# A change to a kernel

A Trainium2 kernel in Tile. Each change is traced through the code before it is run; then its result is given, and at the end why.

## The reference

~~~python
import jax, jax.numpy as jnp
from jax import lax
import numpy as np
D_MODEL = 2048
BATCH = 1
SEQ = 256
DEPTH = 1
N_MIXERS = 2
EXPAND = 2
BRANCH_WIDTH = EXPAND * D_MODEL
SC_WIDTH = 3
LRU_CONV_WIDTH = 4
LRU_HEAD_DIM = 256
LRU_HEADS = BRANCH_WIDTH // LRU_HEAD_DIM
RGLRU_C = 8.0
N_CONV_LAYERS = (DEPTH + 1) // N_MIXERS
N_LRU_LAYERS = DEPTH // N_MIXERS
EPS = 1e-6
kernel_name = "hybrid_shortconv_rglru_adaln"
def rmsnorm(x, g):
    xf = x.astype(jnp.float32)
    y = xf * lax.rsqrt(jnp.mean(xf * xf, axis=-1, keepdims=True) + EPS)
    return (y * g.astype(jnp.float32)).astype(x.dtype)
def adaln(h, c, w, b):
    mod = jnp.einsum('bd,df->bf', jax.nn.silu(c), w) + b
    shift, scale, gate = jnp.split(mod, 3, axis=-1)
    h = h * (1.0 + scale[:, None, :]) + shift[:, None, :]
    return h, gate
def causal_depthwise_conv(u, w):
    width, e = w.shape
    rhs = w[:, None, :].astype(u.dtype)
    return lax.conv_general_dilated(
        u, rhs, window_strides=(1,), padding=[(width - 1, 0)],
        dimension_numbers=('NWC', 'WIO', 'NWC'), feature_group_count=e)
def short_conv_mixer(h, w_in, conv_w, w_out):
    proj = jnp.einsum('bsd,de->bse', h, w_in)
    b_gate, c_gate, v, g = jnp.split(proj, 4, axis=-1)
    u = causal_depthwise_conv(c_gate * v, conv_w)
    y = b_gate * u * jax.nn.silu(g)
    return jnp.einsum('bse,ed->bsd', y, w_out)
def _linear_recurrence_combine(left, right):
    a_l, b_l = left
    a_r, b_r = right
    return a_l * a_r, a_r * b_l + b_r
def rglru_mixer(h, w_in, conv_w, conv_b, w_a, b_a, w_x, b_x, lam, w_out):
    proj = jnp.einsum('bsd,de->bse', h, w_in)
    v, g = jnp.split(proj, 2, axis=-1)
    v = causal_depthwise_conv(v, conv_w) + conv_b
    bsz, seq, e = v.shape
    n_heads, head_dim = w_a.shape[0], w_a.shape[1]
    vh = v.reshape(bsz, seq, n_heads, head_dim)
    r = jax.nn.sigmoid(jnp.einsum('bshi,hij->bshj', vh, w_a) + b_a).reshape(bsz, seq, e)
    i = jax.nn.sigmoid(jnp.einsum('bshi,hij->bshj', vh, w_x) + b_x).reshape(bsz, seq, e)
    log_a = -RGLRU_C * r.astype(jnp.float32) * jax.nn.softplus(-lam.astype(jnp.float32))
    a = jnp.exp(log_a)
    norm_mult = jnp.sqrt(-jnp.expm1(2.0 * log_a))
    b = norm_mult * (i * v).astype(jnp.float32)
    _, hs = lax.associative_scan(_linear_recurrence_combine, (a, b), axis=1)
    y = hs.astype(h.dtype) * jax.nn.silu(g)
    return jnp.einsum('bse,ed->bsd', y, w_out)
def setup_inputs(seed: int = 0) -> dict:
    key = jax.random.key(seed)
    ks = jax.random.split(key, 24)
    D, E, H, Dh = D_MODEL, BRANCH_WIDTH, LRU_HEADS, LRU_HEAD_DIM
    nA, nB = N_CONV_LAYERS, N_LRU_LAYERS
    f32 = jnp.float32
    n = lambda k, shape, s: jax.random.normal(k, shape, f32) * s
    x = jax.random.normal(ks[0], (BATCH, SEQ, D), f32)
    c = jax.random.normal(ks[1], (BATCH, D), f32)
    norm_g = 1.0 + n(ks[2], (DEPTH, D), 0.02)
    ada_w = n(ks[3], (DEPTH, D, 3 * D), 0.5 * D ** -0.5)
    ada_b = n(ks[4], (DEPTH, 3 * D), 0.02)
    sc_w_in = n(ks[5], (nA, D, 4 * E), D ** -0.5)
    sc_conv_w = n(ks[6], (nA, SC_WIDTH, E), SC_WIDTH ** -0.5)
    sc_w_out = n(ks[7], (nA, E, D), E ** -0.5)
    lru_w_in = n(ks[8], (nB, D, 2 * E), D ** -0.5)
    lru_conv_w = n(ks[9], (nB, LRU_CONV_WIDTH, E), LRU_CONV_WIDTH ** -0.5)
    lru_conv_b = n(ks[10], (nB, E), 0.02)
    lru_w_a = n(ks[11], (nB, H, Dh, Dh), Dh ** -0.5)
    lru_b_a = n(ks[12], (nB, H, Dh), 0.02)
    lru_w_x = n(ks[13], (nB, H, Dh, Dh), Dh ** -0.5)
    lru_b_x = n(ks[14], (nB, H, Dh), 0.02)
    a_pow_c = jax.random.uniform(ks[15], (nB, E), f32, minval=0.9, maxval=0.999)
    a0 = a_pow_c ** (1.0 / RGLRU_C)
    lru_lambda = jnp.log(a0) - jnp.log1p(-a0)
    lru_w_out = n(ks[16], (nB, E, D), E ** -0.5)
    final_g = 1.0 + n(ks[17], (D,), 0.02)
    return {
        "x": x, "c": c, "norm_g": norm_g, "ada_w": ada_w, "ada_b": ada_b,
        "sc_w_in": sc_w_in, "sc_conv_w": sc_conv_w, "sc_w_out": sc_w_out,
        "lru_w_in": lru_w_in, "lru_conv_w": lru_conv_w, "lru_conv_b": lru_conv_b,
        "lru_w_a": lru_w_a, "lru_b_a": lru_b_a, "lru_w_x": lru_w_x, "lru_b_x": lru_b_x,
        "lru_lambda": lru_lambda, "lru_w_out": lru_w_out, "final_g": final_g,
    }
def reference(x, c, norm_g, ada_w, ada_b, sc_w_in, sc_conv_w, sc_w_out,
              lru_w_in, lru_conv_w, lru_conv_b, lru_w_a, lru_b_a, lru_w_x, lru_b_x,
              lru_lambda, lru_w_out, final_g):
    for layer in range(DEPTH):
        j = layer // N_MIXERS
        h = rmsnorm(x, norm_g[layer])
        h, gate = adaln(h, c, ada_w[layer], ada_b[layer])
        if layer % N_MIXERS == 0:
            y = short_conv_mixer(h, sc_w_in[j], sc_conv_w[j], sc_w_out[j])
        else:
            y = rglru_mixer(h, lru_w_in[j], lru_conv_w[j], lru_conv_b[j],
                            lru_w_a[j], lru_b_a[j], lru_w_x[j], lru_b_x[j],
                            lru_lambda[j], lru_w_out[j])
        x = x + gate[:, None, :] * y
    return rmsnorm(x, final_g)
_drawn_inputs = setup_inputs
def setup_inputs(seed=0):
    import zlib
    import numpy as np
    out = dict(_drawn_inputs(seed))
    spreads = {}
    factors = {'norm_g': 5.944, 'ada_b': 2.767, 'final_g': 2.829}
    for name, (base, spread) in spreads.items():
        noise = np.random.default_rng([zlib.crc32(name.encode()), seed]).standard_normal(out[name].shape)
        drawn = base * np.exp(spread * noise) if base else spread * noise
        out[name] = __import__('jax').numpy.asarray(drawn.astype(out[name].dtype))
    for name, factor in factors.items():
        out[name] = (out[name] * factor).astype(out[name].dtype)
    return out
~~~

## The kernel

This version passes the check below.

~~~python
from contextlib import ExitStack
import concourse.bass as bass
import concourse.tile as tile
from concourse import mybir
from concourse._compat import with_exitstack
from concourse.masks import make_identity
F32 = mybir.dt.float32
F32R = mybir.dt.float32r
AF = mybir.ActivationFunctionType
ALU = mybir.AluOpType
P = 128
D = 2048
E = 4096
T = 256
KT = D // P
NCT = E // P
TT = T // P
EPS = 1e-6
NS = 12
HALF = 6
GROUPS = [2, 2, 3, 4, 5]
SLOT = 2048
@with_exitstack
def short_conv_layer(ctx: ExitStack, tc: tile.TileContext, x, c, norm_g, ada_w, ada_b, w_in, conv_w, w_out, final_g, out):
    nc = tc.nc
    PSUM = bass.MemoryType.PSUM
    const = ctx.enter_context(tc.tile_pool(name="const", bufs=1))
    wpool = ctx.enter_context(tc.tile_pool(name="wpool", bufs=3))
    psum = ctx.enter_context(tc.tile_pool(name="psum", bufs=6, space=PSUM))
    hpool = ctx.enter_context(tc.tile_pool(name="hpool", bufs=1, side="right"))
    rows1 = const.tile([80, P], F32, tag="rows1", name="rows1")
    rows2 = const.tile([96, P], F32, tag="rows2", name="rows2")
    nc.sync.dma_start(rows1[0:16, :], c.rearrange("o (k p) -> (o k) p", p=P))
    nc.sync.dma_start(rows1[16:32, :], norm_g.rearrange("o (k p) -> (o k) p", p=P))
    nc.sync.dma_start(rows1[32:80, :], ada_b.rearrange("o (k p) -> (o k) p", p=P))
    nc.sync.dma_start(rows2[:, :], conv_w.rearrange("w (k p) -> (w k) p", p=P))
    xt = []
    for t in range(TT):
        xx = wpool.tile([P, SLOT], F32, tag="raw", name=f"x{t}", bufs=5)
        nc.sync.dma_start(xx, x[t * P : (t + 1) * P, :])
        xt.append(xx)
    ident = const.tile([P, P], F32, tag="ident", name="ident")
    make_identity(nc, ident)
    ones = const.tile([P, P], F32, tag="ones", name="ones")
    nc.vector.memset(ones, 1.0)
    eps_t = const.tile([P, 1], F32, tag="eps", name="eps_t")
    nc.vector.memset(eps_t, EPS)
    ssq = const.tile([P, TT], F32, tag="ssq", name="ssq")
    rstd = const.tile([P, TT], F32, tag="rstd", name="rstd")
    for t in range(TT):
        junk = wpool.tile([P, SLOT], F32, tag="raw", name=f"junk{t}", bufs=5)
        nc.scalar.activation(junk, xt[t], AF.Square, accum_out=ssq[:, t : t + 1])
    nc.scalar.activation(rstd, ssq, AF.Sqrt, bias=eps_t, scale=1.0 / D)
    nc.vector.reciprocal(rstd, rstd)
    for t in range(TT):
        nc.vector.tensor_scalar_mul(xt[t], xt[t], rstd[:, t : t + 1])
    vec = const.tile([P, 80], F32, tag="vec", name="vec")
    cw = const.tile([P, 96], F32, tag="cw", name="cw")
    for rows, n, dst in ((rows1, 80, vec), (rows2, 96, cw)):
        tp = psum.tile([P, 512], F32, tag="sm", name="tp_v", bufs=2)
        nc.tensor.transpose(tp[:, :n], rows[:n, :], ident[:n, :n])
        nc.vector.tensor_copy(dst, tp[:, :n])
    sc_ = const.tile([P, KT], F32, tag="silu", name="silu_c")
    nc.scalar.activation(sc_, vec[:, 0:16], AF.Silu)
    gT = vec[:, 16:32]
    b_shift = vec[:, 32:48]
    b_scale = vec[:, 48:64]
    shift = const.tile([P, KT], F32, tag="shift", name="shift")
    scale = const.tile([P, KT], F32, tag="scale", name="scale")
    hT = hpool.tile([P, KT, 2 * T], F32R, tag="big", name="hT")
    n_split = [0]
    def split(raw, n, pool_share=0):
        hi = wpool.tile([P, SLOT], F32R, tag="hi", name="hi")
        lo = wpool.tile([P, SLOT], F32R, tag="lo", name="lo")
        n_split[0] += 1
        eng = nc.gpsimd if pool_share and n_split[0] % pool_share == 0 else nc.vector
        nc.scalar.copy(hi[:, :n], raw[:, :n])
        eng.tensor_tensor(out=lo[:, :n], in0=raw[:, :n], in1=hi[:, :n].bitcast(F32), op=ALU.subtract)
        return hi, lo
    def mm_in(dst, wh, wl, k, first, last, whole_first):
        hh = hT[:, k, 0:T]
        hl = hT[:, k, T : 2 * T]
        nc.tensor.matmul(dst, wh, hh, start=first and whole_first, stop=False, skip_group_check=True)
        nc.tensor.matmul(dst, wh, hl, start=False, stop=False, skip_group_check=True)
        nc.tensor.matmul(dst, wl, hh, start=False, stop=last, skip_group_check=True)
    def conv(ct, u, cv):
        nc.scalar.activation(u, cv, AF.Copy, scale=cw[:, 64 + ct : 65 + ct])
        nc.vector.scalar_tensor_tensor(
            out=u[:, 1:T], in0=cv[:, 0 : T - 1], scalar=cw[:, 32 + ct : 33 + ct], in1=u[:, 1:T], op0=ALU.mult, op1=ALU.add
        )
        nc.vector.scalar_tensor_tensor(
            out=u[:, 2:T], in0=cv[:, 0 : T - 2], scalar=cw[:, ct : ct + 1], in1=u[:, 2:T], op0=ALU.mult, op1=ALU.add
        )
    accp = tc.alloc_tile_pool(name="accp", bufs=1, side="right")
    acc = accp.tile([P, 4, NS, T], F32, tag="acc", name="acc")
    adap = tc.alloc_tile_pool(name="adap", bufs=2)
    k0 = 0
    for g, nk in enumerate(GROUPS):
        w = nk * P
        kk = {2: 8, 3: 4, 4: 4, 5: 2}[nk]
        gv = adap.tile([P, 2, 5 * P], F32, tag="gv", name="gv")
        for part in range(2):
            col = part * D + k0 * P
            for j in range(0, KT, kk):
                at = adap.tile([P, SLOT], F32, tag="at", name="at", bufs=3)
                at3 = at[:, : kk * w].rearrange("p (k f) -> p k f", k=kk)
                nc.sync.dma_start(at3, ada_w[0, j * P : (j + kk) * P, col : col + w].rearrange("(k p) f -> p k f", p=P))
                for i in range(kk):
                    s = sc_[:, j + i : j + i + 1]
                    if j + i == 0:
                        nc.vector.tensor_scalar_mul(gv[:, part, :w], at3[:, i, :], s)
                    else:
                        nc.vector.scalar_tensor_tensor(
                            out=gv[:, part, :w], in0=at3[:, i, :], scalar=s, in1=gv[:, part, :w], op0=ALU.mult, op1=ALU.add
                        )
        ps = psum.tile([P, 512], F32, tag="sm", name="ps_g", bufs=2)
        for part in range(2):
            for i in range(nk):
                j = part * nk + i
                nc.tensor.matmul(ps[:, j : j + 1], gv[:, part, i * P : (i + 1) * P], ones[:, 0:1], start=True, stop=True)
        ks = slice(k0, k0 + nk)
        nc.vector.tensor_tensor(out=shift[:, ks], in0=ps[:, 0:nk], in1=b_shift[:, ks], op=ALU.add)
        nc.vector.tensor_tensor(out=scale[:, ks], in0=ps[:, nk : 2 * nk], in1=b_scale[:, ks], op=ALU.add)
        nc.vector.scalar_tensor_tensor(
            out=scale[:, ks], in0=scale[:, ks], scalar=1.0, in1=gT[:, ks], op0=ALU.add, op1=ALU.mult
        )
        for k in range(k0, k0 + nk):
            tp = psum.tile([P, 512], F32, tag="sm", name="tp_h", bufs=2)
            for t in range(TT):
                nc.tensor.transpose(tp[:, t * P : (t + 1) * P], xt[t][:, k * P : (k + 1) * P], ident)
            hf = const.tile([P, T], F32, tag="hf", name="hf", bufs=2)
            nc.vector.tensor_scalar(
                out=hf, in0=tp[:, :T], scalar1=scale[:, k : k + 1], scalar2=shift[:, k : k + 1], op0=ALU.mult, op1=ALU.add
            )
            nc.scalar.copy(hT[:, k, 0:T], hf)
            nc.vector.tensor_tensor(out=hT[:, k, T : 2 * T], in0=hf, in1=hT[:, k, 0:T].bitcast(F32), op=ALU.subtract)
        for half in range(NS // HALF):
            for q in (1, 2, 3, 0):
                col = q * E + half * HALF * P
                banks = [psum.tile([P, 512], F32, tag="mm", name="mm_s") for _ in range(HALF // 2)]
                for s0 in range(0, nk, 2):
                    sk = min(2, nk - s0)
                    n = sk * HALF * P
                    raw = wpool.tile([P, SLOT], F32, tag="raw", name="raw", bufs=5)
                    r = (k0 + s0) * P
                    nc.sync.dma_start(
                        raw[:, :n].rearrange("p (k f) -> p k f", k=sk),
                        w_in[0, r : r + sk * P, col : col + HALF * P].rearrange("(k p) f -> p k f", p=P),
                    )
                    hi, lo = split(raw, n, 3)
                    for i in range(sk):
                        for m in range(HALF):
                            o = (i * HALF + m) * P
                            dst = banks[m // 2][:, (m % 2) * T : (m % 2 + 1) * T]
                            mm_in(dst, hi[:, o : o + P], lo[:, o : o + P], k0 + s0 + i, s0 + i == 0, s0 + i == nk - 1, m % 2 == 0)
                for b in range(HALF // 2):
                    a = acc[:, q, half * HALF + 2 * b : half * HALF + 2 * b + 2, :].rearrange("p a t -> p (a t)")
                    if g == 0:
                        nc.scalar.copy(a, banks[b])
                    else:
                        nc.vector.tensor_tensor(out=a, in0=banks[b], in1=a, op=ALU.add)
        k0 += nk
    adap.release()
    ysp = ctx.enter_context(tc.tile_pool(name="ysp", bufs=1))
    ys = ysp.tile([P, NS, 2, T], F32R, tag="ys", name="ys")
    for ct in range(0, NS, 2):
        cq, vq, gq, bq = (acc[:, q, ct : ct + 2, :] for q in (1, 2, 3, 0))
        nc.gpsimd.tensor_tensor(out=cq, in0=cq, in1=vq, op=ALU.mult)
        nc.scalar.activation(gq, gq, AF.Silu)
        for j in range(2):
            conv(ct + j, vq[:, j, :], cq[:, j, :])
        nc.gpsimd.tensor_tensor(out=gq, in0=gq, in1=bq, op=ALU.mult)
        nc.vector.tensor_tensor(out=vq, in0=vq, in1=gq, op=ALU.mult)
        nc.scalar.copy(ys[:, ct : ct + 2, 0, :], vq)
        nc.vector.tensor_tensor(
            out=ys[:, ct : ct + 2, 1, :], in0=vq, in1=ys[:, ct : ct + 2, 0, :].bitcast(F32), op=ALU.subtract
        )
    accp.release()
    yrp = ctx.enter_context(tc.tile_pool(name="yrp", bufs=1, side="right"))
    tmp = ctx.enter_context(tc.tile_pool(name="tmp", bufs=1))
    yr = yrp.tile([P, NCT - NS, 2, T], F32R, tag="yr", name="yr")
    gate = yrp.tile([P, D], F32, tag="gate", name="gate")
    nc.sync.dma_start(gate, ada_b[0:1, 2 * D : 3 * D].partition_broadcast(P))
    gate_todo = [(dc, j) for dc in range(4) for j in range(0, KT, 4)]
    gacc = [None]
    def gate_piece():
        if not gate_todo:
            return
        dc, j = gate_todo.pop(0)
        at = wpool.tile([P, SLOT], F32, tag="raw", name="at_g", bufs=5)
        at3 = at.rearrange("p (k f) -> p k f", k=4)
        col = 2 * D + dc * 512
        nc.sync.dma_start(at3, ada_w[0, j * P : (j + 4) * P, col : col + 512].rearrange("(k p) f -> p k f", p=P))
        if j == 0:
            gacc[0] = tmp.tile([P, 512], F32, tag="gacc", name="gacc")
        ga = gacc[0]
        for i in range(4):
            s = sc_[:, j + i : j + i + 1]
            if j + i == 0:
                nc.vector.tensor_scalar_mul(ga, at3[:, i, :], s)
            else:
                nc.vector.scalar_tensor_tensor(out=ga, in0=at3[:, i, :], scalar=s, in1=ga, op0=ALU.mult, op1=ALU.add)
        if j + 4 == KT:
            ps = psum.tile([P, 512], F32, tag="sm", name="ps_gate", bufs=2)
            nc.tensor.matmul(ps, ones, ga, start=True, stop=True)
            gd = gate[:, dc * 512 : (dc + 1) * 512]
            nc.vector.tensor_tensor(out=gd, in0=ps, in1=gd, op=ALU.add)
    KP = 8
    n_piece = 0
    for ct in range(NS, NCT, 2):
        got = {}
        for q in (1, 2, 3, 0):
            bank = psum.tile([P, 512], F32, tag="mm", name="mm_b")
            col = q * E + ct * P
            for kp in range(0, KT, KP):
                raw = wpool.tile([P, SLOT], F32, tag="raw", name="raw", bufs=5)
                nc.sync.dma_start(
                    raw.rearrange("p (k f) -> p k f", k=KP),
                    w_in[0, kp * P : (kp + KP) * P, col : col + 2 * P].rearrange("(k p) f -> p k f", p=P),
                )
                hi, lo = split(raw, SLOT)
                for m in range(2):
                    for i in range(KP):
                        o = (i * 2 + m) * P
                        mm_in(bank[:, m * T : (m + 1) * T], hi[:, o : o + P], lo[:, o : o + P], kp + i, kp + i == 0, kp + i == KT - 1, m == 0)
                n_piece += 1
                if n_piece % 4 == 2:
                    gate_piece()
            if q == 1:
                cv = tmp.tile([P, 2 * T], F32, tag="cv", name="cv", bufs=2)
                nc.scalar.copy(cv, bank)
            elif q == 2:
                nc.vector.tensor_tensor(out=cv, in0=bank, in1=cv, op=ALU.mult)
                u = tmp.tile([P, 2, T], F32, tag="u", name="u")
                for j in range(2):
                    conv(ct + j, u[:, j, :], cv[:, j * T : (j + 1) * T])
            elif q == 3:
                sg = tmp.tile([P, 2, T], F32, tag="sg", name="sg")
                nc.scalar.activation(sg, bank.rearrange("p (a t) -> p a t", a=2), AF.Silu)
                nc.gpsimd.tensor_tensor(out=u, in0=u, in1=sg, op=ALU.mult)
            else:
                y0 = ct - NS
                nc.vector.tensor_tensor(out=u, in0=bank.rearrange("p (a t) -> p a t", a=2), in1=u, op=ALU.mult)
                nc.scalar.copy(yr[:, y0 : y0 + 2, 0, :], u)
                nc.vector.tensor_tensor(
                    out=yr[:, y0 : y0 + 2, 1, :], in0=u, in1=yr[:, y0 : y0 + 2, 0, :].bitcast(F32), op=ALU.subtract
                )
    while gate_todo:
        gate_piece()
    big = hpool.tile([P, 4, D], F32, tag="big", name="big")
    fg = big[:, 2, :]
    for t in range(TT):
        nc.sync.dma_start(big[:, t, :], x[t * P : (t + 1) * P, :])
    nc.sync.dma_start(fg, final_g.rearrange("(o d) -> o d", o=1).partition_broadcast(P))
    fsq = const.tile([P, TT, 4], F32, tag="fsq", name="fsq")
    EP = 4
    for dc in range(4):
        dcs = slice(dc * 512, (dc + 1) * 512)
        po = [psum.tile([P, 512], F32, tag="mm", name="mm_o") for _ in range(TT)]
        for ep in range(0, NCT, EP):
            raw = wpool.tile([P, SLOT], F32, tag="raw", name="raw", bufs=5)
            nc.sync.dma_start(
                raw.rearrange("p (k f) -> p k f", k=EP),
                w_out[0, ep * P : (ep + EP) * P, dcs].rearrange("(k p) f -> p k f", p=P),
            )
            hi, lo = split(raw, SLOT)
            for t in range(TT):
                for i in range(EP):
                    ct = ep + i
                    y = ys[:, ct] if ct < NS else yr[:, ct - NS]
                    yh = y[:, 0, t * P : (t + 1) * P]
                    yl = y[:, 1, t * P : (t + 1) * P]
                    o = slice(i * 512, (i + 1) * 512)
                    nc.tensor.matmul(po[t], yh, hi[:, o], start=ct == 0, stop=False)
                    nc.tensor.matmul(po[t], yh, lo[:, o], start=False, stop=False)
                    nc.tensor.matmul(po[t], yl, hi[:, o], start=False, stop=ct == NCT - 1)
        for t in range(TT):
            r = big[:, t, dcs]
            pr = big[:, 3, (dc % 2) * 1024 + t * 512 : (dc % 2) * 1024 + (t + 1) * 512]
            nc.vector.tensor_tensor(out=pr, in0=po[t], in1=gate[:, dcs], op=ALU.mult)
            nc.vector.tensor_tensor(out=r, in0=r, in1=pr, op=ALU.add)
            nc.scalar.activation(pr, r, AF.Square, accum_out=fsq[:, t, dc : dc + 1])
    for t in range(TT):
        fs = const.tile([P, 1], F32, tag="fs", name="fs", bufs=2)
        nc.vector.reduce_sum(fs, fsq[:, t, :], axis=mybir.AxisListType.X)
        nc.scalar.activation(fs, fs, AF.Sqrt, bias=eps_t, scale=1.0 / D)
        nc.vector.reciprocal(fs, fs)
        for dh in range(2):
            dd = slice(dh * 1024, (dh + 1) * 1024)
            nc.vector.scalar_tensor_tensor(
                out=big[:, t, dd], in0=big[:, t, dd], scalar=fs, in1=fg[:, dd], op0=ALU.mult, op1=ALU.mult
            )
            nc.sync.dma_start(out[t * P : (t + 1) * P, dd], big[:, t, dd])
_INS = ["x", "c", "norm_g", "ada_w", "ada_b", "sc_w_in", "sc_conv_w", "sc_w_out", "final_g"]
def kernel(**inputs):
    import numpy as _np
    import concourse.bacc as _bacc
    from concourse.bass_utils import run_bass_kernel_spmd as _run
    nc = _bacc.Bacc("TRN2", target_bir_lowering=False, num_devices=1)
    arrays, args = {}, []
    for name in _INS:
        a = _np.ascontiguousarray(inputs[name])
        if name in ("x", "sc_conv_w"):
            a = a.reshape(a.shape[1:])
        arrays[f"in_{name}_dram"] = a
        args.append(nc.dram_tensor(f"in_{name}_dram", a.shape, mybir.dt.from_np(a.dtype), kind="ExternalInput").ap())
    args.append(nc.dram_tensor("out_0_dram", (T, D), F32, kind="ExternalOutput").ap())
    with tile.TileContext(nc) as tc:
        short_conv_layer(tc, *args)
    r = _run(nc, [arrays], core_ids=[0])
    return r.results[0]["out_0_dram"].reshape(1, T, D)
~~~

## The check

Each version is built for the chip and then run in the instruction-level simulator with its race detector on. The run must end, and the outputs must be finite and agree with the reference within bounds. A version can fail by a data race, a semaphore race, a deadlock, NaN or inf, wrong values, a read of memory that it has not written, or a refusal by the build. The simulator fills memory that was never written with NaN and refuses most reads of bytes that still belong to an earlier tile. Tile gives a tile its slot at its first write; tiles of one tag take their slots in the order in which the code first writes them, while other ready work may be reordered; a deadlock over slots is found when the kernel is built. The race detector takes semaphore waits and drains, with what follows from them, as order. Queue order serves between TensorE's matmuls and transposes, except in the row-tile case below; on another engine it does not order a compute instruction's write after an earlier compute instruction's read, whatever the distance. It also counts as data races, when nothing orders them, two engines on one PSUM bank and 32-partition quadrant, reads included; two matmuls from different row tiles of one tiling mode into one bank and quadrant; and two Pool instructions in which different Q7 cores both read or both write the same 16 partitions, the cores being counted from each operand's start partition. A wait on an engine's compute instruction covers its earlier compute instructions. Most reads of SBUF or PSUM bytes last written under another tensor's name are refused, padding included.

## Change 1, to the kernel above

~~~diff
--- before.py
+++ after.py
@@ -16,10 +16,39 @@
 NCT = E // P
 TT = T // P
 EPS = 1e-6
-NS = 12
-HALF = 6
-GROUPS = [2, 2, 3, 4, 5]
+CHUNKS = [6, 5, 5]
+NS = sum(CHUNKS)
+ADA = [1, 1, 2, 2, 2, 2, 2, 2, 2]
 SLOT = 2048
+ASLOT = 1024
+QUARTERS = (1, 2, 3, 0)
+def plan():
+    rate = 0.34e6
+    steps, done, ready = [], {}, []
+    load, pe, group = 8.0, 0.0, 0
+    parts = [(ch, q) for ch in range(len(CHUNKS)) for q in QUARTERS]
+    def ada():
+        nonlocal load, group
+        steps.append(("ada", group))
+        load += ADA[group] * 2 * D * P * 4 / rate + 0.3
+        ready.extend([load + 4.0] * ADA[group])
+        group += 1
+    ada()
+    while any(done.get(p, 0) < KT for p in parts):
+        for p in parts:
+            lo = done.get(p, 0)
+            if lo == KT:
+                continue
+            while group < len(ADA) and (len(ready) <= lo or load + ADA[group] * 2 * D * P * 4 / rate < pe - 4.0):
+                ada()
+            pe = max(pe, ready[lo])
+            hi = sum(r <= pe for r in ready)
+            n = (hi - lo) * CHUNKS[p[0]]
+            steps.append(("mm", *p, lo, hi))
+            done[p] = hi
+            load += n * P * P * 4 / rate
+            pe = max(pe, load + 3.0 - n * 0.2) + n * 0.328
+    return steps
 @with_exitstack
 def short_conv_layer(ctx: ExitStack, tc: tile.TileContext, x, c, norm_g, ada_w, ada_b, w_in, conv_w, w_out, final_g, out):
     nc = tc.nc
@@ -28,61 +57,76 @@
     wpool = ctx.enter_context(tc.tile_pool(name="wpool", bufs=3))
     psum = ctx.enter_context(tc.tile_pool(name="psum", bufs=6, space=PSUM))
     hpool = ctx.enter_context(tc.tile_pool(name="hpool", bufs=1, side="right"))
+    def raw_tile(name):
+        return wpool.tile([P, SLOT], F32, tag="raw", name=name, bufs=3)
     rows1 = const.tile([80, P], F32, tag="rows1", name="rows1")
     rows2 = const.tile([96, P], F32, tag="rows2", name="rows2")
     nc.sync.dma_start(rows1[0:16, :], c.rearrange("o (k p) -> (o k) p", p=P))
+    xt = [raw_tile(f"x{t}") for t in range(TT)]
+    for t in range(TT):
+        for dh in range(2):
+            dd = slice(dh * (D // 2), (dh + 1) * (D // 2))
+            nc.sync.dma_start(xt[t][:, dd], x[t * P : (t + 1) * P, dd])
     nc.sync.dma_start(rows1[16:32, :], norm_g.rearrange("o (k p) -> (o k) p", p=P))
     nc.sync.dma_start(rows1[32:80, :], ada_b.rearrange("o (k p) -> (o k) p", p=P))
-    nc.sync.dma_start(rows2[:, :], conv_w.rearrange("w (k p) -> (w k) p", p=P))
-    xt = []
-    for t in range(TT):
-        xx = wpool.tile([P, SLOT], F32, tag="raw", name=f"x{t}", bufs=5)
-        nc.sync.dma_start(xx, x[t * P : (t + 1) * P, :])
-        xt.append(xx)
     ident = const.tile([P, P], F32, tag="ident", name="ident")
     make_identity(nc, ident)
     ones = const.tile([P, P], F32, tag="ones", name="ones")
     nc.vector.memset(ones, 1.0)
     eps_t = const.tile([P, 1], F32, tag="eps", name="eps_t")
     nc.vector.memset(eps_t, EPS)
-    ssq = const.tile([P, TT], F32, tag="ssq", name="ssq")
+    ssq = const.tile([P, 2, TT], F32, tag="ssq", name="ssq")
     rstd = const.tile([P, TT], F32, tag="rstd", name="rstd")
+    junk = wpool.tile([P, SLOT], F32, tag="hi", name="junk")
     for t in range(TT):
-        junk = wpool.tile([P, SLOT], F32, tag="raw", name=f"junk{t}", bufs=5)
-        nc.scalar.activation(junk, xt[t], AF.Square, accum_out=ssq[:, t : t + 1])
-    nc.scalar.activation(rstd, ssq, AF.Sqrt, bias=eps_t, scale=1.0 / D)
+        for dh in range(2):
+            dd = slice(dh * (D // 2), (dh + 1) * (D // 2))
+            nc.scalar.activation(junk[:, dd], xt[t][:, dd], AF.Square, accum_out=ssq[:, dh, t : t + 1])
+    nc.vector.tensor_tensor(out=rstd, in0=ssq[:, 0, :], in1=ssq[:, 1, :], op=ALU.add)
+    nc.scalar.activation(rstd, rstd, AF.Sqrt, bias=eps_t, scale=1.0 / D)
     nc.vector.reciprocal(rstd, rstd)
-    for t in range(TT):
-        nc.vector.tensor_scalar_mul(xt[t], xt[t], rstd[:, t : t + 1])
+    for dh in range(2):
+        dd = slice(dh * (D // 2), (dh + 1) * (D // 2))
+        for t in range(TT):
+            nc.vector.tensor_scalar_mul(xt[t][:, dd], xt[t][:, dd], rstd[:, t : t + 1])
+    hT = hpool.tile([P, KT, 2 * T], F32R, tag="big", name="hT")
+    hh_ = hT[:, :, 0:T]
+    hl_ = hT[:, :, T : 2 * T]
+    x0 = const.tile([P, T], F32, tag="x0", name="x0")
     vec = const.tile([P, 80], F32, tag="vec", name="vec")
     cw = const.tile([P, 96], F32, tag="cw", name="cw")
-    for rows, n, dst in ((rows1, 80, vec), (rows2, 96, cw)):
+    silu_c = const.tile([P, KT], F32, tag="silu", name="silu_c")
+    def turn(rows, n, lo, dst):
         tp = psum.tile([P, 512], F32, tag="sm", name="tp_v", bufs=2)
-        nc.tensor.transpose(tp[:, :n], rows[:n, :], ident[:n, :n])
-        nc.vector.tensor_copy(dst, tp[:, :n])
-    sc_ = const.tile([P, KT], F32, tag="silu", name="silu_c")
-    nc.scalar.activation(sc_, vec[:, 0:16], AF.Silu)
+        nc.tensor.transpose(tp[:, : n - lo], rows[lo:n, :], ident[lo:n, lo:n])
+        nc.vector.tensor_copy(dst, tp[:, : n - lo])
+    turn(rows1, 16, 0, vec[:, 0:16])
+    nc.scalar.activation(silu_c, vec[:, 0:16], AF.Silu)
+    for k in range(0, KT, 2):
+        tp = psum.tile([P, 2, T], F32, tag="sm", name="tp_x", bufs=2)
+        for i in range(2):
+            for t in range(TT):
+                nc.tensor.transpose(tp[:, i, t * P : (t + 1) * P], xt[t][:, (k + i) * P : (k + i + 1) * P], ident)
+        if k == 0:
+            nc.scalar.copy(x0, tp[:, 0, :])
+        nc.scalar.copy(hh_[:, k : k + 2, :], tp)
+        nc.vector.tensor_tensor(
+            out=hl_[:, k : k + 2, :], in0=tp, in1=hh_[:, k : k + 2, :].bitcast(F32), op=ALU.subtract
+        )
+    turn(rows1, 80, 0, vec)
     gT = vec[:, 16:32]
     b_shift = vec[:, 32:48]
     b_scale = vec[:, 48:64]
+    nc.sync.dma_start(rows2[:, :], conv_w.rearrange("w (k p) -> (w k) p", p=P))
+    turn(rows2, 96, 0, cw)
     shift = const.tile([P, KT], F32, tag="shift", name="shift")
     scale = const.tile([P, KT], F32, tag="scale", name="scale")
-    hT = hpool.tile([P, KT, 2 * T], F32R, tag="big", name="hT")
-    n_split = [0]
-    def split(raw, n, pool_share=0):
+    def split(raw, n):
         hi = wpool.tile([P, SLOT], F32R, tag="hi", name="hi")
         lo = wpool.tile([P, SLOT], F32R, tag="lo", name="lo")
-        n_split[0] += 1
-        eng = nc.gpsimd if pool_share and n_split[0] % pool_share == 0 else nc.vector
         nc.scalar.copy(hi[:, :n], raw[:, :n])
-        eng.tensor_tensor(out=lo[:, :n], in0=raw[:, :n], in1=hi[:, :n].bitcast(F32), op=ALU.subtract)
+        nc.vector.tensor_tensor(out=lo[:, :n], in0=raw[:, :n], in1=hi[:, :n].bitcast(F32), op=ALU.subtract)
         return hi, lo
-    def mm_in(dst, wh, wl, k, first, last, whole_first):
-        hh = hT[:, k, 0:T]
-        hl = hT[:, k, T : 2 * T]
-        nc.tensor.matmul(dst, wh, hh, start=first and whole_first, stop=False, skip_group_check=True)
-        nc.tensor.matmul(dst, wh, hl, start=False, stop=False, skip_group_check=True)
-        nc.tensor.matmul(dst, wl, hh, start=False, stop=last, skip_group_check=True)
     def conv(ct, u, cv):
         nc.scalar.activation(u, cv, AF.Copy, scale=cw[:, 64 + ct : 65 + ct])
         nc.vector.scalar_tensor_tensor(
@@ -91,90 +135,113 @@
         nc.vector.scalar_tensor_tensor(
             out=u[:, 2:T], in0=cv[:, 0 : T - 2], scalar=cw[:, ct : ct + 1], in1=u[:, 2:T], op0=ALU.mult, op1=ALU.add
         )
+    def split_y(dst, y):
+        nc.scalar.copy(dst[:, :, 0, :], y)
+        nc.vector.tensor_tensor(out=dst[:, :, 1, :], in0=y, in1=dst[:, :, 0, :].bitcast(F32), op=ALU.subtract)
     accp = tc.alloc_tile_pool(name="accp", bufs=1, side="right")
     acc = accp.tile([P, 4, NS, T], F32, tag="acc", name="acc")
     adap = tc.alloc_tile_pool(name="adap", bufs=2)
-    k0 = 0
-    for g, nk in enumerate(GROUPS):
+    adas = ada_w[0].rearrange("(k p) (s f) -> p k s f", p=P, s=3)
+    def ada_group(k0, nk):
         w = nk * P
-        kk = {2: 8, 3: 4, 4: 4, 5: 2}[nk]
-        gv = adap.tile([P, 2, 5 * P], F32, tag="gv", name="gv")
-        for part in range(2):
-            col = part * D + k0 * P
-            for j in range(0, KT, kk):
-                at = adap.tile([P, SLOT], F32, tag="at", name="at", bufs=3)
-                at3 = at[:, : kk * w].rearrange("p (k f) -> p k f", k=kk)
-                nc.sync.dma_start(at3, ada_w[0, j * P : (j + kk) * P, col : col + w].rearrange("(k p) f -> p k f", p=P))
-                for i in range(kk):
-                    s = sc_[:, j + i : j + i + 1]
-                    if j + i == 0:
-                        nc.vector.tensor_scalar_mul(gv[:, part, :w], at3[:, i, :], s)
-                    else:
-                        nc.vector.scalar_tensor_tensor(
-                            out=gv[:, part, :w], in0=at3[:, i, :], scalar=s, in1=gv[:, part, :w], op0=ALU.mult, op1=ALU.add
-                        )
+        kk = ASLOT // (2 * w)
+        gv = adap.tile([P, 2, 2 * P], F32, tag="gv", name="gv")
+        g2 = gv[:, :, :w]
+        for j in range(0, KT, kk):
+            at = adap.tile([P, ASLOT], F32, tag="at", name="at", bufs=4)
+            at4 = at.rearrange("p (k s f) -> p k s f", k=kk, s=2)
+            for s in range(2):
+                nc.sync.dma_start(at4[:, :, s, :], adas[:, j : j + kk, s, k0 * P : k0 * P + w])
+            for i in range(kk):
+                s = silu_c[:, j + i : j + i + 1]
+                if j + i == 0:
+                    nc.vector.tensor_scalar_mul(g2, at4[:, i], s)
+                else:
+                    nc.vector.scalar_tensor_tensor(out=g2, in0=at4[:, i], scalar=s, in1=g2, op0=ALU.mult, op1=ALU.add)
         ps = psum.tile([P, 512], F32, tag="sm", name="ps_g", bufs=2)
-        for part in range(2):
+        for s in range(2):
             for i in range(nk):
-                j = part * nk + i
-                nc.tensor.matmul(ps[:, j : j + 1], gv[:, part, i * P : (i + 1) * P], ones[:, 0:1], start=True, stop=True)
+                j = s * nk + i
+                nc.tensor.matmul(ps[:, j : j + 1], gv[:, s, i * P : (i + 1) * P], ones[:, 0:1], start=True, stop=True)
         ks = slice(k0, k0 + nk)
+        nc.vector.tensor_tensor(out=scale[:, ks], in0=ps[:, nk : 2 * nk], in1=b_scale[:, ks], op=ALU.add)
         nc.vector.tensor_tensor(out=shift[:, ks], in0=ps[:, 0:nk], in1=b_shift[:, ks], op=ALU.add)
-        nc.vector.tensor_tensor(out=scale[:, ks], in0=ps[:, nk : 2 * nk], in1=b_scale[:, ks], op=ALU.add)
         nc.vector.scalar_tensor_tensor(
             out=scale[:, ks], in0=scale[:, ks], scalar=1.0, in1=gT[:, ks], op0=ALU.add, op1=ALU.mult
         )
         for k in range(k0, k0 + nk):
-            tp = psum.tile([P, 512], F32, tag="sm", name="tp_h", bufs=2)
-            for t in range(TT):
-                nc.tensor.transpose(tp[:, t * P : (t + 1) * P], xt[t][:, k * P : (k + 1) * P], ident)
-            hf = const.tile([P, T], F32, tag="hf", name="hf", bufs=2)
-            nc.vector.tensor_scalar(
-                out=hf, in0=tp[:, :T], scalar1=scale[:, k : k + 1], scalar2=shift[:, k : k + 1], op0=ALU.mult, op1=ALU.add
+            if k == 0:
+                hf = x0
+            else:
+                hf = const.tile([P, T], F32, tag="hf", name="hf", bufs=2)
+                nc.vector.tensor_tensor(out=hf, in0=hh_[:, k].bitcast(F32), in1=hl_[:, k].bitcast(F32), op=ALU.add)
+            nc.scalar.activation(hf, hf, AF.Identity, bias=shift[:, k : k + 1], scale=scale[:, k : k + 1])
+            nc.scalar.copy(hh_[:, k], hf)
+            nc.vector.tensor_tensor(out=hl_[:, k], in0=hf, in1=hh_[:, k].bitcast(F32), op=ALU.subtract)
+    after = mybir.DependencyInfo(mybir.DependencyClass.NoSync, mybir.DependencyReason.DATA)
+    def part(ch, q, k0, k1):
+        n_ct = CHUNKS[ch]
+        ct0 = sum(CHUNKS[:ch])
+        col = q * E + ct0 * P
+        nb = (n_ct + 1) // 2
+        banks = [psum.tile([P, 512], F32, tag="mm", name="mm_s") for _ in range(nb)]
+        step = SLOT // (n_ct * P)
+        for s0 in range(k0, k1, step):
+            sk = min(step, k1 - s0)
+            n = sk * n_ct * P
+            raw = raw_tile("raw_s")
+            nc.sync.dma_start(
+                raw[:, :n].rearrange("p (k f) -> p k f", k=sk),
+                w_in[0, s0 * P : (s0 + sk) * P, col : col + n_ct * P].rearrange("(k p) f -> p k f", p=P),
             )
-            nc.scalar.copy(hT[:, k, 0:T], hf)
-            nc.vector.tensor_tensor(out=hT[:, k, T : 2 * T], in0=hf, in1=hT[:, k, 0:T].bitcast(F32), op=ALU.subtract)
-        for half in range(NS // HALF):
-            for q in (1, 2, 3, 0):
-                col = q * E + half * HALF * P
-                banks = [psum.tile([P, 512], F32, tag="mm", name="mm_s") for _ in range(HALF // 2)]
-                for s0 in range(0, nk, 2):
-                    sk = min(2, nk - s0)
-                    n = sk * HALF * P
-                    raw = wpool.tile([P, SLOT], F32, tag="raw", name="raw", bufs=5)
-                    r = (k0 + s0) * P
-                    nc.sync.dma_start(
-                        raw[:, :n].rearrange("p (k f) -> p k f", k=sk),
-                        w_in[0, r : r + sk * P, col : col + HALF * P].rearrange("(k p) f -> p k f", p=P),
-                    )
-                    hi, lo = split(raw, n, 3)
-                    for i in range(sk):
-                        for m in range(HALF):
-                            o = (i * HALF + m) * P
-                            dst = banks[m // 2][:, (m % 2) * T : (m % 2 + 1) * T]
-                            mm_in(dst, hi[:, o : o + P], lo[:, o : o + P], k0 + s0 + i, s0 + i == 0, s0 + i == nk - 1, m % 2 == 0)
-                for b in range(HALF // 2):
-                    a = acc[:, q, half * HALF + 2 * b : half * HALF + 2 * b + 2, :].rearrange("p a t -> p (a t)")
-                    if g == 0:
-                        nc.scalar.copy(a, banks[b])
-                    else:
-                        nc.vector.tensor_tensor(out=a, in0=banks[b], in1=a, op=ALU.add)
-        k0 += nk
-    adap.release()
-    ysp = ctx.enter_context(tc.tile_pool(name="ysp", bufs=1))
-    ys = ysp.tile([P, NS, 2, T], F32R, tag="ys", name="ys")
-    for ct in range(0, NS, 2):
-        cq, vq, gq, bq = (acc[:, q, ct : ct + 2, :] for q in (1, 2, 3, 0))
-        nc.gpsimd.tensor_tensor(out=cq, in0=cq, in1=vq, op=ALU.mult)
+            hi, lo = split(raw, n)
+            for i in range(sk):
+                k = s0 + i
+                hh, hl = hh_[:, k], hl_[:, k]
+                for m in range(n_ct):
+                    o = slice((i * n_ct + m) * P, (i * n_ct + m + 1) * P)
+                    dst = banks[m // 2][:, (m % 2) * T : (m % 2 + 1) * T]
+                    first = nc.tensor.matmul(dst, hi[:, o], hh, start=k == k0 and m % 2 == 0, stop=False, skip_group_check=True)
+                    if k == k0 and m % 2 == 0:
+                        opener = first
+                    elif k == k0:
+                        tc.add_manual_dep(first.ins, opener.ins.name, after, reason="the bank's flags are cleared first")
+                    nc.tensor.matmul(dst, hi[:, o], hl, start=False, stop=False, skip_group_check=True)
+                    nc.tensor.matmul(dst, lo[:, o], hh, start=False, stop=k == k1 - 1, skip_group_check=True)
+        for b in range(nb):
+            nm = min(2, n_ct - 2 * b)
+            a = acc[:, q, ct0 + 2 * b : ct0 + 2 * b + nm, :].rearrange("p a t -> p (a t)")
+            if k0 == 0:
+                nc.scalar.copy(a, banks[b][:, : nm * T])
+            else:
+                nc.vector.tensor_tensor(out=a, in0=banks[b][:, : nm * T], in1=a, op=ALU.add)
+    def mixed(ct, n):
+        cq, vq, gq, bq = (acc[:, q, ct : ct + n, :] for q in QUARTERS)
+        nc.vector.tensor_tensor(out=cq, in0=cq, in1=vq, op=ALU.mult)
         nc.scalar.activation(gq, gq, AF.Silu)
-        for j in range(2):
+        for j in range(n):
             conv(ct + j, vq[:, j, :], cq[:, j, :])
-        nc.gpsimd.tensor_tensor(out=gq, in0=gq, in1=bq, op=ALU.mult)
+        nc.vector.tensor_tensor(out=gq, in0=gq, in1=bq, op=ALU.mult)
         nc.vector.tensor_tensor(out=vq, in0=vq, in1=gq, op=ALU.mult)
-        nc.scalar.copy(ys[:, ct : ct + 2, 0, :], vq)
-        nc.vector.tensor_tensor(
-            out=ys[:, ct : ct + 2, 1, :], in0=vq, in1=ys[:, ct : ct + 2, 0, :].bitcast(F32), op=ALU.subtract
-        )
+        split_y(ys[:, ct : ct + n], vq)
+    whole = [0] * len(CHUNKS)
+    ys = None
+    for step in plan():
+        if step[0] == "ada":
+            g = step[1]
+            ada_group(sum(ADA[:g]), ADA[g])
+            if g == len(ADA) - 1:
+                adap.release()
+                ysp = ctx.enter_context(tc.tile_pool(name="ysp", bufs=1))
+                ys = ysp.tile([P, NS, 2, T], F32R, tag="ys", name="ys")
+        else:
+            _, ch, q, k0, k1 = step
+            part(ch, q, k0, k1)
+            whole[ch] += k1 == KT
+            if k1 == KT and whole[ch] == 4:
+                ct0 = sum(CHUNKS[:ch])
+                for ct in range(0, CHUNKS[ch], 2):
+                    mixed(ct0 + ct, min(2, CHUNKS[ch] - ct))
     accp.release()
     yrp = ctx.enter_context(tc.tile_pool(name="yrp", bufs=1, side="right"))
     tmp = ctx.enter_context(tc.tile_pool(name="tmp", bufs=1))
@@ -187,15 +254,14 @@
         if not gate_todo:
             return
         dc, j = gate_todo.pop(0)
-        at = wpool.tile([P, SLOT], F32, tag="raw", name="at_g", bufs=5)
+        at = raw_tile("at_g")
         at3 = at.rearrange("p (k f) -> p k f", k=4)
-        col = 2 * D + dc * 512
-        nc.sync.dma_start(at3, ada_w[0, j * P : (j + 4) * P, col : col + 512].rearrange("(k p) f -> p k f", p=P))
+        nc.sync.dma_start(at3, adas[:, j : j + 4, 2, dc * 512 : (dc + 1) * 512])
         if j == 0:
             gacc[0] = tmp.tile([P, 512], F32, tag="gacc", name="gacc")
         ga = gacc[0]
         for i in range(4):
-            s = sc_[:, j + i : j + i + 1]
+            s = silu_c[:, j + i : j + i + 1]
             if j + i == 0:
                 nc.vector.tensor_scalar_mul(ga, at3[:, i, :], s)
             else:
@@ -208,12 +274,11 @@
     KP = 8
     n_piece = 0
     for ct in range(NS, NCT, 2):
-        got = {}
-        for q in (1, 2, 3, 0):
-            bank = psum.tile([P, 512], F32, tag="mm", name="mm_b")
+        for q in QUARTERS:
+            banks = [psum.tile([P, 2, T], F32, tag="mm", name="mm_b") for _ in range(2)]
             col = q * E + ct * P
             for kp in range(0, KT, KP):
-                raw = wpool.tile([P, SLOT], F32, tag="raw", name="raw", bufs=5)
+                raw = raw_tile("raw")
                 nc.sync.dma_start(
                     raw.rearrange("p (k f) -> p k f", k=KP),
                     w_in[0, kp * P : (kp + KP) * P, col : col + 2 * P].rearrange("(k p) f -> p k f", p=P),
@@ -221,30 +286,32 @@
                 hi, lo = split(raw, SLOT)
                 for m in range(2):
                     for i in range(KP):
-                        o = (i * 2 + m) * P
-                        mm_in(bank[:, m * T : (m + 1) * T], hi[:, o : o + P], lo[:, o : o + P], kp + i, kp + i == 0, kp + i == KT - 1, m == 0)
+                        k = kp + i
+                        o = slice((i * 2 + m) * P, (i * 2 + m + 1) * P)
+                        nc.tensor.matmul(
+                            banks[m].rearrange("p a t -> p (a t)"), hi[:, o], hT[:, k, :], start=k == 0, stop=False, skip_group_check=True
+                        )
+                        nc.tensor.matmul(banks[m][:, 0, :], lo[:, o], hh_[:, k], start=False, stop=k == KT - 1, skip_group_check=True)
                 n_piece += 1
                 if n_piece % 4 == 2:
                     gate_piece()
+            z = tmp.tile([P, 2, T], F32, tag=f"z{q}", name=f"z{q}", bufs=1)
+            for m in range(2):
+                nc.scalar.copy(z[:, m, :], banks[m][:, 1, :])
+                nc.vector.tensor_tensor(out=z[:, m, :], in0=banks[m][:, 0, :], in1=z[:, m, :], op=ALU.add)
             if q == 1:
-                cv = tmp.tile([P, 2 * T], F32, tag="cv", name="cv", bufs=2)
-                nc.scalar.copy(cv, bank)
+                zc = z
             elif q == 2:
-                nc.vector.tensor_tensor(out=cv, in0=bank, in1=cv, op=ALU.mult)
-                u = tmp.tile([P, 2, T], F32, tag="u", name="u")
+                nc.vector.tensor_tensor(out=zc, in0=z, in1=zc, op=ALU.mult)
                 for j in range(2):
-                    conv(ct + j, u[:, j, :], cv[:, j * T : (j + 1) * T])
+                    conv(ct + j, z[:, j, :], zc[:, j, :])
+                u = z
             elif q == 3:
-                sg = tmp.tile([P, 2, T], F32, tag="sg", name="sg")
-                nc.scalar.activation(sg, bank.rearrange("p (a t) -> p a t", a=2), AF.Silu)
-                nc.gpsimd.tensor_tensor(out=u, in0=u, in1=sg, op=ALU.mult)
-            else:
-                y0 = ct - NS
-                nc.vector.tensor_tensor(out=u, in0=bank.rearrange("p (a t) -> p a t", a=2), in1=u, op=ALU.mult)
-                nc.scalar.copy(yr[:, y0 : y0 + 2, 0, :], u)
-                nc.vector.tensor_tensor(
-                    out=yr[:, y0 : y0 + 2, 1, :], in0=u, in1=yr[:, y0 : y0 + 2, 0, :].bitcast(F32), op=ALU.subtract
-                )
+                nc.scalar.activation(z, z, AF.Silu)
+                nc.vector.tensor_tensor(out=u, in0=u, in1=z, op=ALU.mult)
+            else:
+                nc.vector.tensor_tensor(out=u, in0=z, in1=u, op=ALU.mult)
+                split_y(yr[:, ct - NS : ct - NS + 2], u)
     while gate_todo:
         gate_piece()
     big = hpool.tile([P, 4, D], F32, tag="big", name="big")
@@ -254,43 +321,60 @@
     nc.sync.dma_start(fg, final_g.rearrange("(o d) -> o d", o=1).partition_broadcast(P))
     fsq = const.tile([P, TT, 4], F32, tag="fsq", name="fsq")
     EP = 4
-    for dc in range(4):
-        dcs = slice(dc * 512, (dc + 1) * 512)
-        po = [psum.tile([P, 512], F32, tag="mm", name="mm_o") for _ in range(TT)]
-        for ep in range(0, NCT, EP):
-            raw = wpool.tile([P, SLOT], F32, tag="raw", name="raw", bufs=5)
-            nc.sync.dma_start(
-                raw.rearrange("p (k f) -> p k f", k=EP),
-                w_out[0, ep * P : (ep + EP) * P, dcs].rearrange("(k p) f -> p k f", p=P),
-            )
-            hi, lo = split(raw, SLOT)
-            for t in range(TT):
-                for i in range(EP):
-                    ct = ep + i
-                    y = ys[:, ct] if ct < NS else yr[:, ct - NS]
-                    yh = y[:, 0, t * P : (t + 1) * P]
-                    yl = y[:, 1, t * P : (t + 1) * P]
-                    o = slice(i * 512, (i + 1) * 512)
-                    nc.tensor.matmul(po[t], yh, hi[:, o], start=ct == 0, stop=False)
-                    nc.tensor.matmul(po[t], yh, lo[:, o], start=False, stop=False)
-                    nc.tensor.matmul(po[t], yl, hi[:, o], start=False, stop=ct == NCT - 1)
-        for t in range(TT):
-            r = big[:, t, dcs]
-            pr = big[:, 3, (dc % 2) * 1024 + t * 512 : (dc % 2) * 1024 + (t + 1) * 512]
-            nc.vector.tensor_tensor(out=pr, in0=po[t], in1=gate[:, dcs], op=ALU.mult)
-            nc.vector.tensor_tensor(out=r, in0=r, in1=pr, op=ALU.add)
-            nc.scalar.activation(pr, r, AF.Square, accum_out=fsq[:, t, dc : dc + 1])
-    for t in range(TT):
+    LATE = 3
+    def out_mm(po, t, ep, hi, lo):
+        for i in range(EP):
+            ct = ep * EP + i
+            y = ys[:, ct] if ct < NS else yr[:, ct - NS]
+            yh = y[:, 0, t * P : (t + 1) * P]
+            yl = y[:, 1, t * P : (t + 1) * P]
+            o = slice(i * 512, (i + 1) * 512)
+            nc.tensor.matmul(po, yh, hi[:, o], start=ct == 0, stop=False)
+            nc.tensor.matmul(po, yh, lo[:, o], start=False, stop=False)
+            nc.tensor.matmul(po, yl, hi[:, o], start=False, stop=ct == NCT - 1)
+    def finish(t):
         fs = const.tile([P, 1], F32, tag="fs", name="fs", bufs=2)
         nc.vector.reduce_sum(fs, fsq[:, t, :], axis=mybir.AxisListType.X)
         nc.scalar.activation(fs, fs, AF.Sqrt, bias=eps_t, scale=1.0 / D)
         nc.vector.reciprocal(fs, fs)
         for dh in range(2):
             dd = slice(dh * 1024, (dh + 1) * 1024)
-            nc.vector.scalar_tensor_tensor(
-                out=big[:, t, dd], in0=big[:, t, dd], scalar=fs, in1=fg[:, dd], op0=ALU.mult, op1=ALU.mult
+            if dh == 0:
+                nc.scalar.activation(big[:, t, dd], big[:, t, dd], AF.Copy, scale=fs)
+            else:
+                nc.vector.tensor_scalar_mul(big[:, t, dd], big[:, t, dd], fs)
+            nc.sync.dma_start(out[t * P : (t + 1) * P, dd], big[:, t, dd])
+    for dc in range(4):
+        dcs = slice(dc * 512, (dc + 1) * 512)
+        po = [psum.tile([P, 512], F32, tag="mm", name="mm_o") for _ in range(TT)]
+        n_ep = NCT // EP
+        late = []
+        for ep in range(n_ep):
+            raw = raw_tile("raw_o")
+            nc.sync.dma_start(
+                raw.rearrange("p (k f) -> p k f", k=EP),
+                w_out[0, ep * EP * P : (ep + 1) * EP * P, dcs].rearrange("(k p) f -> p k f", p=P),
             )
-            nc.sync.dma_start(out[t * P : (t + 1) * P, dd], big[:, t, dd])
+            hi, lo = split(raw, SLOT)
+            out_mm(po[0], 0, ep, hi, lo)
+            if dc == 3 and ep >= n_ep - LATE:
+                late.append((ep, hi, lo))
+            else:
+                out_mm(po[1], 1, ep, hi, lo)
+        def gated(t):
+            r = big[:, t, dcs]
+            pr = big[:, 3, (dc % 2) * 1024 + t * 512 : (dc % 2) * 1024 + (t + 1) * 512]
+            nc.vector.tensor_tensor(out=pr, in0=po[t], in1=gate[:, dcs], op=ALU.mult)
+            nc.vector.tensor_tensor(out=r, in0=r, in1=pr, op=ALU.add)
+            nc.scalar.activation(pr, r, AF.Square, accum_out=fsq[:, t, dc : dc + 1])
+            nc.vector.tensor_tensor(out=r, in0=r, in1=fg[:, dcs], op=ALU.mult)
+        gated(0)
+        if dc == 3:
+            finish(0)
+        for ep, hi, lo in late:
+            out_mm(po[1], 1, ep, hi, lo)
+        gated(1)
+    finish(1)
 _INS = ["x", "c", "norm_g", "ada_w", "ada_b", "sc_w_in", "sc_conv_w", "sc_w_out", "final_g"]
 def kernel(**inputs):
     import numpy as _np
~~~

### Trace

1. Hunks in order.
   - Constants: `CHUNKS = [6, 5, 5]`, so NS = 16; `ADA`, `ASLOT`, and a host-side `plan()`.
   - Prologue: tag `raw` drops to 3 slots; x loads and squares run in halves; junk moves to tag `hi`; `ssq` is [P,2,TT]; x is transposed early into hT, with `x0` kept aside.
   - `ada_group` has new `at`/`gv` shapes and modulates hT in place.
   - `part` uses 3 `mm` banks and adds a manual dependency; `mixed` and `split_y` replace the inline mixer.
   - The second phase uses two full banks per quarter and `z{q}` tiles.
   - The tail adds `out_mm`, `gated`, `finish` and a `late` list.

2. SBUF per partition.
   - const: rows1, rows2, ident, ones 2048; eps, ssq, rstd padded 96; x0 1024; vec 320; cw 384; silu, shift, scale 192; hf 2048; fsq 32; fs 64. Sum 6208.
   - wpool: 9 × 8192 = 73728. hT 32768. acc 4·16·256·4 = 65536.
   - With adap (gv 2 × 2048, at 4 × 4096 = 20480) the total is 198720. After `adap.release()`, ys adds 32768, giving 211008.
   - The budget is about 208 KiB (224 − 16 KiB). The earlier version needs 5184 + 90112 + 32768 + 49152 + 34816 = 212032 in its first phase and passes, so 211008 fits.
   - Later, acc gives way to yr 32768 and gate 8192, with tmp 10240, which is smaller.
   - PSUM: `mm` 6 + `sm` 2 = 8 banks.

3. Does `plan()` emit legal steps? ADA sums to 16.
   - `ready` only grows in value. `pe = max(pe, ready[lo])` makes `hi` at least lo+1, so every step advances, and `hi` never exceeds the columns already emitted by `ada`.
   - The first step of any part has lo = 0, so `if k0 == 0` copies into acc before any add.
   - A part can reach 16 only after all nine groups, so `ys` is assigned before `mixed` runs. `whole[ch] == 4` fires once per chunk.

4. Prologue reads.
   - `turn(rows1, 16, 0, vec[:, 0:16])` reads only the c rows, already loaded. The later `turn(rows1, 80, 0, vec)` rewrites vec[:,0:16] with the same values, after the Silu read through tracked dependencies.
   - `accum_out=ssq[:, dh, t : t + 1]` fills all four columns before the add into `rstd`.
   - x0 and x1 take two raw slots and the next raw takes the third; the x slots free after the transposes. Nothing ahead of those transposes needs a fourth raw slot.

5. Can ACT and DVE meet on the `tp_x` bank? ACT reads it for `x0` and `hh_`; DVE then reads `tp` with `in1=hh_[:, k : k + 2, :]`. DVE needs the ACT copy's output, and that wait covers the earlier `x0` copy. Four 128-column transposes fill the whole 2 KiB bank, so no unwritten column is read. The subtract has only one PSUM input, as VectorE requires.

6. `ada_group`: nk = 1 gives w = 128, kk = 4, and 4·2·128 = 1024. nk = 2 gives w = 256, kk = 2, and 2·2·256 = 1024. Both rearrangements match ASLOT.
   - `adas[:, j : j + kk, s, ...]` with s = 0 is shift and s = 1 is scale, matching `ps[:, 0:nk]` and `ps[:, nk : 2 * nk]`.
   - Each `start=True` matmul writes its own column. The Trainium skill's PSUM page says a first matmul clears bits over the bank, not data, so finished columns survive.

7. Is h still right after in-place modulation? For k = 0, `hf = x0`; for others `hf` is hh + hl, the split normalised x, recovered to within the rounding of the low part. `AF.Identity` applies scale (1+scale)·g and bias shift, both [P,1] operands. hh and hl are then rewritten from hf through F32R outputs. Matmuls for column k are emitted only afterwards, and Tile tracks the read-after-write on hT.

8. `part`: step is 2048//768 = 2 for six columns (n up to 1536) and 2048//640 = 3 for five (1920), both within SLOT.
   - For even m the first matmul has start and clears the bank; odd m's first matmul finds clear bits and overwrites. Could the scheduler move the odd one ahead, since the columns are disjoint? `tc.add_manual_dep(first.ins, opener.ins.name, after, ...)` orders it after the opener, and TensorE writes land in issue order. The argument form is the documented from-instruction and target name; the text does not spell out direction, but the reason string fits "first waits on opener".
   - With five columns bank 2 holds only m = 4. `nm = min(2, 5 - 4) = 1` reads only 256 written columns. acc slices cover 0–5, 6–10, 11–15.

9. `mixed`: cq becomes c·v, conv overwrites vq from cq, then silu(g)·b multiplies in. The trailing single tile uses n = 1 and `cw` column ct0+4. Moving the products from Pool to DVE is legal; all SBUF operands start at partition 0. `split_y` writes both ys halves.

10. Second phase, ct 16 to 30. `banks[m]` gets hi × [hh|hl] with start at k = 0, covering all 512 columns, then lo × hh adds into columns 0–255. The overlapping writes are tracked, and no other opener touches the bank.
    - Evacuation: ACT copies the second half to z, then DVE adds the first half with z as input, so that same data dependency separates the two bank readers.
    - z1 becomes c·v; z2 is overwritten by conv only after its read; z3 is silu; z0 multiplies. Each `z{q}` has a single slot under its own tag, and the next ct's write follows the last reader. No cycle among tags appears.

11. Tail: does `late` starve slots? At dc = 3 pieces 5, 6, 7 hold all three hi and three lo slots. No split follows them, and `gated(0)` and `finish(0)` use neither tag; the deferred `out_mm` calls then read them. po[1] still goes ct 0 to 31, with stop at 31.
    - `gated` squares r into `fsq` before `r * fg`, so the mean is of the ungained sum; `finish` multiplies by rstd. That equals the final rmsnorm.
    - `finish(0)` runs after all four fsq columns of t = 0. `scale=fs` is a [P,1] SBUF operand on ACT.
    - `big` reuses hT's slot at its first DMA, after hT's readers. pr in big[:,3] is written before it is read.

12. Weighing: nothing followed to a failure. The riskiest access is the half-bank accumulation without start in `part`, ordered by the manual dependency on `opener`; next is ys beside acc, closed by the byte sum 211008. Residual doubt lies in that dependency's builder form. The forecast is a pass.

Verdict before the run: it passes the check (chance of passing: 86 in 100).

### Result

The version passed the check.

## Why change 1 passed

A near version gave wrong values:

~~~text
output 0 (1, 256, 2048): relative error 2.215e-01 (under 2e-2 is asked for); farthest at (0, 144, 1279): -4.355027198791504 for -14.756002426147461
~~~

From that version to this one:

~~~diff
--- before.py
+++ after.py
@@ -179,4 +179,5 @@
             nc.scalar.copy(hh_[:, k], hf)
             nc.vector.tensor_tensor(out=hl_[:, k], in0=hf, in1=hh_[:, k].bitcast(F32), op=ALU.subtract)
+    after = mybir.DependencyInfo(mybir.DependencyClass.NoSync, mybir.DependencyReason.DATA)
     def part(ch, q, k0, k1):
         n_ct = CHUNKS[ch]
@@ -201,5 +202,9 @@
                     o = slice((i * n_ct + m) * P, (i * n_ct + m + 1) * P)
                     dst = banks[m // 2][:, (m % 2) * T : (m % 2 + 1) * T]
-                    nc.tensor.matmul(dst, hi[:, o], hh, start=k == k0 and m % 2 == 0, stop=False, skip_group_check=True)
+                    first = nc.tensor.matmul(dst, hi[:, o], hh, start=k == k0 and m % 2 == 0, stop=False, skip_group_check=True)
+                    if k == k0 and m % 2 == 0:
+                        opener = first
+                    elif k == k0:
+                        tc.add_manual_dep(first.ins, opener.ins.name, after, reason="the bank's flags are cleared first")
                     nc.tensor.matmul(dst, hi[:, o], hl, start=False, stop=False, skip_group_check=True)
                     nc.tensor.matmul(dst, lo[:, o], hh, start=False, stop=k == k1 - 1, skip_group_check=True)
@@ -220,5 +225,5 @@
         nc.vector.tensor_tensor(out=vq, in0=vq, in1=gq, op=ALU.mult)
         split_y(ys[:, ct : ct + n], vq)
-    groups_left = len(ADA)
+    whole = [0] * len(CHUNKS)
     ys = None
     for step in plan():
@@ -233,5 +238,6 @@
             _, ch, q, k0, k1 = step
             part(ch, q, k0, k1)
-            if q == QUARTERS[-1] and k1 == KT:
+            whole[ch] += k1 == KT
+            if k1 == KT and whole[ch] == 4:
                 ct0 = sum(CHUNKS[:ch])
                 for ct in range(0, CHUNKS[ch], 2):
~~~

The easiest break is the moment `mixed` runs. `plan()` gives quarters of one chunk unequal column ranges, because `ready` grows inside a pass. By hand, the fifth pass starts chunk 0 at column 8; q = 1 and q = 2 get `hi` = 14. Before q = 3 the test `load + ... < pe - 4.0` holds (about 246.7 against 250.5), the last ada group is emitted, and q = 3 and q = 0 reach 16. Quarters 1 and 2 get columns 14 and 15 only in the next pass.

The near version's `if q == QUARTERS[-1] and k1 == KT:` therefore ran `mixed` for chunk 0 with c and v two columns short, and later adds landed in an `acc` already consumed. Finite wrong values follow, as in the message: 6 of 32 channel tiles are affected, which fits 2.215e-01 in size. `whole[ch] += k1 == KT` with `whole[ch] == 4` waits for all four quarters. The rule comes from the code: Tile orders conflicting accesses as the code writes them and cannot move a sum ahead of its use.

The edge on `opener` was added at the same time. It keeps the bank's flag clear first, by the Trainium skill's PSUM page, but the message does not show that its absence did harm; that edge alone is not run.

On a chip. No chip run of this version is shown, and a pass in the simulator leaves that open.

The trace in hindsight. The forecast was right. Step 3 holds the deciding line, "`whole[ch] == 4` fires once per chunk", but it did not run `plan()` to the end, so it missed that q = 0 finishes before q = 1 and q = 2 of chunk 0. The last step ranked the manual dependency and the byte sum as the main risks instead. The sum recounts to 211008 and the pass agrees. Step 8 took the direction of `tc.add_manual_dep` partly from its reason string; the build accepted the call, and the pass fits that direction without proving it.

To carry over. When a host-side plan hands accumulation ranges to several parts unevenly, run it to the last pass and check that the consumer waits for every part, not for the one listed last.
